# A change to a kernel

A Trainium2 kernel in Tile for eight cores. Each change is traced through the code before it is run; then its result is given, and at the end why.

## The reference

~~~python
import jax
import jax.numpy as jnp
from jax import lax
import numpy as np
D_MODEL = 1024
BATCH = 1
SEQ = 1024
DEPTH = 1
D_LRU = 1024
LRU_BLOCKS = 4
LRU_BLOCK_W = D_LRU // LRU_BLOCKS
CONV_W = 4
LRU_C = 8.0
D_HGRN = 1024
HGRN_EXPAND = 128
HGRN_HEADS = D_HGRN // HGRN_EXPAND
HGRN_DK = HGRN_EXPAND
HGRN_DV = D_HGRN // HGRN_HEADS
CHUNK = 64
D_MIX = D_LRU + D_HGRN
D_IN = 2 * D_LRU + 4 * D_HGRN
EPS = 1e-6
kernel_name = 'hymba_style_rglru_hgrn2_block'
def rmsnorm(x, w):
    xf = x.astype(jnp.float32)
    y = xf * lax.rsqrt(jnp.mean(xf * xf, axis=-1, keepdims=True) + EPS)
    return (y * w.astype(jnp.float32)).astype(x.dtype)
def causal_depthwise_conv(x, w, b):
    seq = x.shape[1]
    xp = jnp.pad(x, ((0, 0), (CONV_W - 1, 0), (0, 0)))
    y = b
    for k in range(CONV_W):
        y = y + w[k] * xp[:, k:k + seq, :]
    return y
def rg_lru(x, w_a, b_a, w_x, b_x, lam):
    bsz, seq, _ = x.shape
    xf = x.astype(jnp.float32)
    xb = xf.reshape(bsz, seq, LRU_BLOCKS, LRU_BLOCK_W)
    r = jax.nn.sigmoid(jnp.einsum('bsnh,nhk->bsnk', xb, w_a.astype(jnp.float32)) + b_a.astype(jnp.float32)).reshape(bsz, seq, D_LRU)
    i = jax.nn.sigmoid(jnp.einsum('bsnh,nhk->bsnk', xb, w_x.astype(jnp.float32)) + b_x.astype(jnp.float32)).reshape(bsz, seq, D_LRU)
    log_a = -LRU_C * r * jax.nn.softplus(-lam.astype(jnp.float32))
    a = jnp.exp(log_a)
    u = jnp.sqrt(-jnp.expm1(2.0 * log_a)) * (i * xf)
    def combine(left, right):
        a_l, h_l = left
        a_r, h_r = right
        return a_l * a_r, a_r * h_l + h_r
    _, h = lax.associative_scan(combine, (a, u), axis=1)
    return h.astype(x.dtype)
def hgrn2_chunked(q, k, v, g):
    bsz, seq = q.shape[0], q.shape[1]
    n_chunks = seq // CHUNK
    def to_chunks(t):
        return t.reshape(bsz, n_chunks, CHUNK, HGRN_HEADS, t.shape[-1]).transpose(1, 0, 3, 2, 4)
    mask = jnp.tril(jnp.ones((CHUNK, CHUNK), dtype=bool))
    def step(state, inp):
        qc, kc, vc, gc = inp
        b = jnp.cumsum(gc, axis=2)
        o_inter = jnp.einsum('bhtk,bhkv->bhtv', qc * jnp.exp(b), state)
        diff = b[:, :, :, None, :] - b[:, :, None, :, :]
        decay = jnp.where(mask[:, :, None], jnp.exp(jnp.minimum(diff, 0.0)), 0.0)
        scores = jnp.einsum('bhtk,bhsk,bhtsk->bhts', qc, kc, decay)
        o_intra = jnp.einsum('bhts,bhsv->bhtv', scores, vc)
        b_last = b[:, :, -1:, :]
        new_state = jnp.exp(b_last[:, :, 0, :, None]) * state + jnp.einsum('bhsk,bhsv->bhkv', kc * jnp.exp(b_last - b), vc)
        return new_state, o_inter + o_intra
    s0 = jnp.zeros((bsz, HGRN_HEADS, HGRN_DK, HGRN_DV), jnp.float32)
    _, o = lax.scan(step, s0, (to_chunks(q), to_chunks(k), to_chunks(v), to_chunks(g)))
    return o.transpose(1, 0, 3, 2, 4).reshape(bsz, seq, HGRN_HEADS, HGRN_DV)
def setup_float32(seed: int = 0) -> dict:
    key = jax.random.key(0)
    ks = jax.random.split(key, 14)
    f32 = jnp.float32
    def nrm(k, shape, scale):
        return scale * jax.random.normal(k, shape, f32)
    x = nrm(ks[0], (BATCH, SEQ, D_MODEL), 1.0)
    pre_norm_w = 1.0 + nrm(ks[1], (DEPTH, D_MODEL), 0.05)
    w_in = nrm(ks[2], (DEPTH, D_MODEL, D_IN), D_MODEL ** -0.5)
    conv_w = nrm(ks[3], (DEPTH, CONV_W, D_LRU), CONV_W ** -0.5)
    conv_b = nrm(ks[4], (DEPTH, D_LRU), 0.01)
    lru_w_a = nrm(ks[5], (DEPTH, LRU_BLOCKS, LRU_BLOCK_W, LRU_BLOCK_W), LRU_BLOCK_W ** -0.5)
    lru_b_a = nrm(ks[6], (DEPTH, LRU_BLOCKS, LRU_BLOCK_W), 0.01)
    lru_w_x = nrm(ks[7], (DEPTH, LRU_BLOCKS, LRU_BLOCK_W, LRU_BLOCK_W), LRU_BLOCK_W ** -0.5)
    lru_b_x = nrm(ks[8], (DEPTH, LRU_BLOCKS, LRU_BLOCK_W), 0.01)
    a_pow_c = jax.random.uniform(ks[9], (DEPTH, D_LRU), f32, 0.9, 0.999)
    s = a_pow_c ** (1.0 / LRU_C)
    lru_lambda = jnp.log(s) - jnp.log1p(-s)
    hgrn_lb_logits = nrm(ks[10], (DEPTH + 1, D_HGRN), 0.1)
    hgrn_gnorm_w = 1.0 + nrm(ks[11], (DEPTH, D_HGRN), 0.05)
    w_out = nrm(ks[12], (DEPTH, D_MIX, D_MODEL), D_MIX ** -0.5)
    post_norm_w = 1.0 + nrm(ks[13], (DEPTH, D_MODEL), 0.05)
    return {'x': x, 'pre_norm_w': pre_norm_w, 'w_in': w_in, 'conv_w': conv_w, 'conv_b': conv_b,
            'lru_w_a': lru_w_a, 'lru_b_a': lru_b_a, 'lru_w_x': lru_w_x, 'lru_b_x': lru_b_x,
            'lru_lambda': lru_lambda, 'hgrn_lb_logits': hgrn_lb_logits, 'hgrn_gnorm_w': hgrn_gnorm_w,
            'w_out': w_out, 'post_norm_w': post_norm_w}
def reference_float32(x, pre_norm_w, w_in, conv_w, conv_b, lru_w_a, lru_b_a, lru_w_x, lru_b_x,
              lru_lambda, hgrn_lb_logits, hgrn_gnorm_w, w_out, post_norm_w):
    bsz, seq, _ = x.shape
    dt = x.dtype
    f32 = jnp.float32
    lower_bounds = jnp.cumsum(jax.nn.softmax(hgrn_lb_logits.astype(f32), axis=0), axis=0)
    split_at = [D_LRU, 2 * D_LRU, 2 * D_LRU + D_HGRN, 2 * D_LRU + 2 * D_HGRN, 2 * D_LRU + 3 * D_HGRN]
    def heads(t):
        return t.reshape(bsz, seq, HGRN_HEADS, -1)
    h = x
    for layer in range(DEPTH):
        u = rmsnorm(h, pre_norm_w[layer])
        p = jnp.einsum('bsd,de->bse', u, w_in[layer])
        lru_x, lru_gate, q, f_raw, v, hgrn_gate = jnp.split(p, split_at, axis=-1)
        xc = causal_depthwise_conv(lru_x, conv_w[layer], conv_b[layer])
        y_lru = rg_lru(xc, lru_w_a[layer], lru_b_a[layer], lru_w_x[layer], lru_b_x[layer],
                       lru_lambda[layer]) * jax.nn.silu(lru_gate)
        lb = lower_bounds[layer]
        f = lb + (1.0 - lb) * jax.nn.sigmoid(f_raw.astype(f32))
        o = hgrn2_chunked(heads(jax.nn.silu(q.astype(f32))), heads(1.0 - f),
                          heads(v.astype(f32)), heads(jnp.log(f)))
        o = rmsnorm(o, hgrn_gnorm_w[layer].reshape(HGRN_HEADS, HGRN_DV)).reshape(bsz, seq, D_HGRN)
        y_hgrn = (o * jax.nn.silu(hgrn_gate.astype(f32))).astype(dt)
        y = jnp.einsum('bsm,md->bsd', jnp.concatenate([y_lru.astype(dt), y_hgrn], axis=-1), w_out[layer])
        h = h + rmsnorm(y, post_norm_w[layer]).astype(dt)
    return h
_drawn_inputs = setup_float32
def setup_float32(seed=0):
    import zlib
    import numpy as np
    out = dict(_drawn_inputs(seed))
    spreads = {}
    factors = {'lru_b_a': 64.0, 'lru_b_x': 49.826, 'hgrn_lb_logits': 6.672}
    for name, (base, spread) in spreads.items():
        noise = np.random.default_rng([zlib.crc32(name.encode()), seed]).standard_normal(out[name].shape)
        drawn = base * np.exp(spread * noise) if base else spread * noise
        out[name] = jnp.asarray(drawn.astype(out[name].dtype))
    for name, factor in factors.items():
        out[name] = (out[name] * factor).astype(out[name].dtype)
    return out
def setup_inputs():
    return {k: jnp.asarray(v).astype(jnp.bfloat16) for k, v in setup_float32(0).items()}
def reference(**inputs):
    out = reference_float32(**{k: v.astype(jnp.float32) for k, v in inputs.items()})
    return jax.tree.map(lambda v: v.astype(jnp.bfloat16), out)
~~~

## The kernel

This version passes the check below.

~~~python
import ml_dtypes
import numpy as np
import concourse.bass as bass
from concourse import mybir
from concourse.libnrt import PhysicalAddress, get_dma_mask_from_physical, logical_to_physical_core_id
BF = mybir.dt.bfloat16
F32 = mybir.dt.float32
AF = mybir.ActivationFunctionType
OP = mybir.AluOpType
GROUPS = [list(range(8))]
EPS = 1e-6
NL = 6
def input_shard_spec():
    ax = ("core_a", "core_b", "hbm")
    return {
        "x": (None, ax, None),
        "hgrn_lb_logits": (None, ax),
        "lru_lambda": (None, ax),
        "hgrn_gnorm_w": (None, ax),
        "lru_b_a": (None, ("core_a", "core_b"), "hbm"),
        "lru_b_x": (None, ("core_a", "core_b"), "hbm"),
    }
def _peer(arm, rank):
    node = arm.node_id_4
    base = arm.logical - arm.logical % 8
    return PhysicalAddress.from_phys(logical_to_physical_core_id(base + rank, node), node_id=node)
def _mask(a, b):
    return get_dma_mask_from_physical(a.phys, b.phys)
def _masks():
    s = np.arange(32)[:, None]
    t = np.arange(32)[None, :]
    m = np.zeros((128, NL, 32), np.float32)
    for lv in range(NL):
        if lv == 0:
            k = (s == t)
        else:
            h = 1 << (lv - 1)
            k = (s // (2 * h) == t // (2 * h)) & ((s // h) % 2 == 0) & ((t // h) % 2 == 1)
        m[:, lv, :] = np.tile(k.astype(np.float32), (4, 1))
    return m
def kernel(tc, ins, outs):
    nc = tc.nc
    out = outs[0]
    x = ins["x"]
    w_in = ins["w_in"]
    pid = nc.partition_id()
    par = pid % 2
    own = pid * 128
    prt = nc.s_assert_within((pid + 1 - par * 2) * 128, 0, 896)
    from contextlib import ExitStack
    with ExitStack() as st:
        cp = st.enter_context(tc.sbuf_pool(name="const", bufs=1))
        wp = st.enter_context(tc.sbuf_pool(name="work", bufs=2))
        cas = st.enter_context(tc.sbuf_pool(name="cas", bufs=14))
        pm = st.enter_context(tc.psum_pool(name="pm", bufs=3))
        psm = st.enter_context(tc.psum_pool(name="psm", bufs=1))
        pmi = st.enter_context(tc.psum_pool(name="pmi", bufs=3))
        xa = cp.tile([128, 1024], BF, name="xa")
        nc.scalar.dma_start(out=xa[:], in_=x[0, :, :])
        prew = cp.tile([128, 1024], BF, name="prew")
        nc.scalar.dma_start(out=prew[:], in_=ins["pre_norm_w"][0:1, :].to_broadcast([128, 1024]))
        pb = cp.tile([128, 16], BF, name="pb")
        nc.gpsimd.memset(pb[:], 0.0)
        ncg = nc.gpsimd
        idt = nc.inline_tensor(np.eye(128).astype(ml_dtypes.bfloat16), name="idt")
        ident = cp.tile([128, 128], BF, name="ident")
        nc.sync.dma_start(out=ident[:], in_=idt[:, :])
        def col(dst, ap):
            (ncg if dst == 8 else nc.sync).dma_start(out=pb[:, dst:dst + 1], in_=ap.unsqueeze(1), allow_slow_non_contiguous=True)
        def late_cols():
            nc.sync.dma_start(out=pb[:, 13:15], in_=ins["hgrn_lb_logits"][:, :].rearrange("k c -> c k"), allow_slow_non_contiguous=True)
            col(12, ins["lru_lambda"][0, :])
            col(10, ins["lru_b_a"][0, :, :].flatten())
            col(11, ins["lru_b_x"][0, :, :].flatten())
            col(15, ins["hgrn_gnorm_w"][0, :])
        cw = ins["conv_w"][0, :, :].rearrange("k c -> c k")
        ncg.dma_start(out=pb[:, 0:4], in_=cw[bass.ds(own, 128), :], allow_slow_non_contiguous=True)
        col(8, ins["conv_b"][0, bass.ds(own, 128)])
        wi = w_in[0, :, :].rearrange("(t p) c -> p t c", p=128)
        goff = {"lx": own, "gate": own + 1024, "q": own + 2048, "f": own + 3072, "v": own + 4096, "hg": own + 5120}
        wsb = {}
        def load_w(g, after=None):
            wsb[g] = cp.tile([128, 8, 128], BF, name="w_" + g)
            i = nc.sync.dma_start(out=wsb[g][:], in_=wi[:, :, bass.ds(goff[g], 128)])
            if after is not None:
                dep(i, after, True)
        def dep(i, j, sync):
            cl = mybir.DependencyClass.Sync if sync else mybir.DependencyClass.NoSync
            tc.add_manual_dep(i.ins, j.ins.name, mybir.DependencyInfo(cl, mybir.DependencyReason.DATA), reason="order")
        ones = cp.tile([128, 128], BF, name="ones")
        nc.vector.memset(ones[:], 1.0 / 128)
        epsb = cp.tile([128, 2], F32, name="epsb")
        nc.vector.memset(epsb[:, 0:1], EPS)
        nc.vector.memset(epsb[:, 1:2], float(np.log(0.5)))
        tiny = cp.tile([128, 1], F32, name="tiny")
        nc.vector.memset(tiny[:], 1e-19)
        for g in ["f", "lx"]:
            load_w(g)
        late_cols()
        wg = {}
        mk = cp.tile([128, NL, 32], mybir.dt.int32, name="mk")
        pairs = cp.tile([128, 128], F32, name="pairs")
        def load_gates(after):
            for g, nm in (("a", "lru_w_a"), ("x", "lru_w_x")):
                wg[g] = cp.tile([128, 2, 128], BF, name="wg_" + g)
                flat = ins[nm][0, :, :, :].rearrange("n h k -> (n h) k")
                dep(nc.sync.dma_start(out=wg[g][:, 0, :], in_=flat[bass.ds(own, 128), bass.ds(par * 128, 128)]), after, True)
                nc.sync.dma_start(out=wg[g][:, 1, :], in_=flat[bass.ds(prt, 128), bass.ds(par * 128, 128)])
            mtab = nc.inline_tensor(_masks().astype(np.int32), name="mtab")
            dep(nc.sync.dma_start(out=mk[:], in_=mtab[:, :, :]), after, True)
        wo = cp.tile([128, 16, 1024], BF, name="wo")
        wpb = cp.tile([128, 512], BF, name="wpb")
        xr = cp.tile([128, 2, 512], BF, name="xr")
        xs = cp.tile([128, 2, 512], BF, name="xs")
        wov = ins["w_out"][0, :, :].rearrange("(t p) c -> p t c", p=128)
        def load_wo(i, after):
            dep(nc.sync.dma_start(out=wo[:, 2 * i:2 * i + 2, :], in_=wov[:, 2 * i:2 * i + 2, :]), after, True)
        def load_late(after):
            pair = np.zeros((128, 128), np.float32)
            for i in range(128):
                for j in range(128):
                    if i % 64 == j % 64:
                        pair[i, j] = 1.0 / 1024
            prt_t = nc.inline_tensor(pair, name="pairt")
            dep(nc.sync.dma_start(out=pairs[:], in_=prt_t[:, :]), after, True)
            for c in range(2):
                dep(nc.sync.dma_start(out=wpb[64 * c:64 * c + 64, :], in_=ins["post_norm_w"][0:1, c * 512:(c + 1) * 512].to_broadcast([64, 512])), after, True)
                for h in range(2):
                    dep(nc.sync.dma_start(out=xs[64 * c:64 * c + 64, h, :], in_=x[0, 64 * h:64 * h + 64, c * 512:(c + 1) * 512]), after, True)
        junk0 = cp.tile([128, 1], F32, name="junk0")
        pf = cp.tile([128, 16], F32, name="pf")
        last = [None]
        def chain(i):
            if last[0] is not None:
                tc.add_manual_dep(i.ins, last[0].ins.name, mybir.DependencyInfo(mybir.DependencyClass.NoSync, mybir.DependencyReason.DATA), reason="act order")
            last[0] = i
            return i
        uT = [cp.tile([128, 8, 2, 128], BF, name=f"uT{i}") for i in range(4)]
        ug = [cp.tile([128, 2, 128], BF, name=f"ug{i}") for i in range(4)]
        lxs = cp.tile([128, 1027], BF, name="lxs")
        XC = [cp.tile([128, 512], BF, name=f"XC{h}") for h in range(2)]
        xco = cp.tile([128, 2, 512], BF, name="xco")
        nc.gpsimd.memset(lxs[:, 0:3], 0.0)
        hs = cp.tile([128, 1024], F32, name="hs")
        S = cp.tile([128, 9, 128], F32, name="S")
        nc.vector.memset(S[:, 0, :], 0.0)
        sfull = [cp.tile([128, 4, 128], BF, name=f"sfull{h}") for h in range(2)]
        for h in range(2):
            nc.vector.memset(sfull[h][:], 0.0)
        Y = [[cp.tile([128, 8, 64], BF, name=f"Y{h}{j}") for j in range(2)] for h in range(2)]
        Yr = [[cp.tile([128, 8, 64], BF, name=f"Yr{h}{j}") for j in range(2)] for h in range(2)]
        og = [cp.tile([128, 512], BF, name=f"og{h}") for h in range(2)]
        dma_gate = [None]
        ug_last = [None]
        xc_last = [None, None]
        k_last = [None]
        OG = [[uT[2 * h + i][:].rearrange("p r d t -> p (r d t)").rearrange("p (r f) -> p r f", r=4) for i in range(2)] for h in range(2)]
        def phase_a():
            ss = wp.tile([128, 2], F32, name="ss")
            junk = wp.tile([128, 1024], BF, name="junk")
            (nc.scalar.preload_act_table_set("natural_log_exp_and_others"))
            (nc.scalar.activation(junk[:, 0:512], xa[:, 0:512], AF.Square, accum_out=ss[:, 0:1]))
            nc.vector.scalar_tensor_tensor(junk[:, 512:1024], xa[:, 512:1024], 1.0, xa[:, 512:1024], OP.mult, OP.mult, accum_out=ss[:, 1:2])
            st_ = wp.tile([128, 1], F32, name="st_")
            nc.vector.tensor_tensor(st_[:], ss[:, 0:1], ss[:, 1:2], OP.add)
            l = wp.tile([128, 2], F32, name="lnx")
            (nc.scalar.activation(l[:, 0:1], st_[:], AF.Ln, bias=epsb[:, 0:1], scale=1.0 / 1024))
            (nc.scalar.activation(l[:, 1:2], l[:, 0:1], AF.Exp, scale=-0.5))
            un = wp.tile([128, 1024], BF, name="un")
            ps = []
            for hf in range(2):
                cs = slice(hf * 512, (hf + 1) * 512)
                nc.vector.scalar_tensor_tensor(un[:, cs], xa[:, cs], l[:, 1:2], prew[:, cs], OP.mult, OP.mult)
                p = pm.tile([128, 4, 128], BF, name="mm")
                ps.append(p)
                for dd in range(4):
                    d = hf * 4 + dd
                    nc.tensor.transpose(p[:, dd, :], un[:, d * 128:(d + 1) * 128], ident[:])
            for i in range(4):
                src = ps[i // 2][:, 2 * (i % 2):2 * (i % 2) + 2, :]
                if i % 2 == 0:
                    nc.vector.tensor_copy(ug[i][:], src)
                else:
                    dma_gate[0] = nc.scalar.activation(ug[i][:], src, AF.Copy)
            for i in range(4):
                inc = cc.remote_dma_broadcast_einops(uT[i][:].rearrange("p r d t -> p r (d t)"), ug[i][:].rearrange("p d t -> p (d t)"), remote_sem=cc.sems[i], repeat="R p f -> S p R f")
                cc.wait_inc(cc.sems[i], inc, acquire=[uT[i][:]])
            p = pm.tile([128, 512], F32, name="mm")
            for i in range(9):
                nc.tensor.matmul(p[:], lhsT=ident[:], rhs=un[:, 0:512], start=True, stop=True)
        def proj_d(p, h, g, i):
            for d in (2 * i, 2 * i + 1):
                nc.tensor.matmul(p[:], lhsT=wsb[g][:, d, :], rhs=uT[i][:, 4 * h:4 * h + 4, d % 2, :], start=(d == 0), stop=(d == 7))
        early = {}
        def proj_early(keys):
            for k in keys:
                early[k] = pm.tile([128, 512], F32, name="mm")
            for i in range(4):
                for k in keys:
                    proj_d(early[k], *k, i)
        def proj(h, g):
            if (h, g) in early:
                return early.pop((h, g))
            p = pm.tile([128, 512], F32, name="mm") if (h, g) != (1, "lx") else pmi.tile([128, 512], F32, name="mi")
            for i in range(4):
                proj_d(p, h, g, i)
            return p
        H = [dict() for _ in range(2)]
        def s_f(h):
            p = proj(h, "f")
            tf = wp.tile([128, 512], F32, name="tf")
            nc.scalar.activation(tf[:], p[:], AF.Tanh, scale=0.5)
            f = wp.tile([128, 512], F32, name="f")
            nc.vector.tensor_scalar(f[:], tf[:], fB, fA, OP.mult, OP.add)
            H[h].update(tf=tf, f=f, Ts=[f])
        def s_k0(h):
            k0 = wp.tile([128, 512], BF, name="k0")
            nc.scalar.activation(k0[:], H[h]['tf'][:], AF.Identity, bias=fB, scale=nfB)
            H[h].update(Ks=[k0])
        def s_t(h, l):
            T2 = wp.tile([128, 512 >> (l + 1)], F32, name=f"T{l}")
            Tv = H[h]['Ts'][l][:].rearrange("p (b two) -> p b two", two=2)
            nc.vector.tensor_tensor(T2[:], Tv[:, :, 0], Tv[:, :, 1], OP.mult)
            H[h]['Ts'].append(T2)
        def s_q(h):
            p = proj(h, "q")
            q = wp.tile([128, 512], BF, name="q")
            nc.scalar.activation(q[:], p[:], AF.Silu)
            H[h].update(q=q)
        def s_q0(h):
            Q = wp.tile([128, 512], BF, name="Q0")
            nc.vector.tensor_tensor(Q[:], H[h]['q'][:], H[h]['f'][:], OP.mult)
            H[h].update(Qs=[Q])
        def s_conv(h):
            p = proj(h, "lx")
            nc.scalar.activation(lxs[:, 3 + h * 512:3 + (h + 1) * 512], p[:], AF.Copy)
            H[h].update(lxp=p)
        def s_acc(h):
            p = H[h]['lxp']
            acc = wp.tile([128, 512], F32, name="acc")
            nc.scalar.activation(acc[:], p[:], AF.Identity, bias=pf[:, 8:9], scale=pf[:, 3:4])
            H[h].update(acc=acc)
        def s_tap(h, kk):
            acc = H[h]['acc']
            b = h * 512
            o = xco[:, h, :] if kk == 0 else acc[:]
            nc.vector.scalar_tensor_tensor(o, lxs[:, b + kk:b + kk + 512], pf[:, kk:kk + 1], acc[:], OP.mult, OP.add)
            H[h].update(xcs=[xco[:, h, :], XC[h][:]])
        def s_p2p(h):
            for arm in tc.SwitchCoreId([mybir.EngineType.Pool]):
                to = _peer(arm, arm.logical % 8 ^ 1)
                cc.remote_dma(XC[h][:], xco[:, h, :], remote_sem=cc.sems[4 + h], pid=to.pnc, routing_id=to.rid, dma_engine_mask=_mask(arm.pa, to))
                cc.wait_inc(cc.sems[4 + h], _mask(to, arm.pa).bit_count(), acquire=[XC[h][:]])
        def s_xr():
            for arm in tc.SwitchCoreId([mybir.EngineType.Pool]):
                me = arm.logical % 8
                for i in range(2):
                    to = _peer(arm, 2 * (me % 4) + i)
                    cc.remote_dma(xr[:, me // 4, :], xs[:, i, :], remote_sem=cc.sems[10], pid=to.pnc, routing_id=to.rid, dma_engine_mask=_mask(arm.pa, to))
                cc.wait_inc(cc.sems[10], sum(_mask(_peer(arm, 4 * h + me // 2), arm.pa).bit_count() for h in range(2)), acquire=[xr[:]])
        def copy(eng, o, i):
            if eng is nc.scalar:
                return eng.activation(o, i, AF.Copy)
            return eng.tensor_copy(o, i)
        def s_v(h, cs=range(4)):
            if 0 in cs:
                H[h]['vp'] = pmi.tile([128, 512], F32, name="mi")
            p = H[h]['vp']
            for c in cs:
                for d in range(8):
                    nc.tensor.matmul(p[:, c * 128:(c + 1) * 128], lhsT=uT[d // 2][:, 4 * h + c, d % 2, :], rhs=wsb["v"][:, d, :], start=(d == 0), stop=(d == 7))
        def s_ve(h, eng):
            p = H[h]['vp']
            v = wp.tile([128, 4, 128], BF, name="v")
            copy(eng, v[:].rearrange("p a b -> p (a b)"), p[:])
            H[h].update(v=v)
        def s_silu(h, g, nm):
            p = proj(h, g)
            t = wp.tile([128, 512], BF, name=nm)
            nc.scalar.activation(t[:], p[:], AF.Silu)
            H[h][nm] = t
        def s_ri(h):
            xcs = H[h]['xcs']
            tr = []
            for g, b in (("a", hba), ("x", hbx)):
                p = pm.tile([128, 512], F32, name="mm")
                for j in range(2):
                    nc.tensor.matmul(p[:], lhsT=wg[g][:, j, :], rhs=xcs[j], start=(j == 0), stop=(j == 1))
                t_ = wp.tile([128, 512], F32, name="t" + g)
                nc.scalar.activation(t_[:], p[:], AF.Tanh, bias=b, scale=0.5)
                tr.append(t_)
            th = wp.tile([128, 512], F32, name="th")
            nc.scalar.activation(th[:], tr[0][:], AF.Tanh, bias=nc1, scale=nc1)
            H[h].update(tr=tr, th=th)
        def s_xi(h):
            xi = wp.tile([128, 512], F32, name="xi")
            nc.gpsimd.tensor_tensor(xi[:], H[h]['tr'][1][:], H[h]['xcs'][0], OP.mult)
            nc.gpsimd.tensor_tensor(xi[:], xi[:], H[h]['xcs'][0], OP.add)
            H[h].update(xi=xi)
        def s_sdg(h):
            sdg = wp.tile([128, 4, 32], BF, name="sdg")
            nc.gpsimd.memset(sdg[:], 0.0)
            H[h].update(sdg=sdg)
        def s_cas(h):
            Ks, Qs = H[h]['Ks'], H[h]['Qs']
            lv_in = [(Ks[0], H[h]['q']), *zip(Ks, Qs)]
            (K, Q), T = lv_in[8], H[h]['Ts'][7]
            sd_ps = psm.tile([128, NL * 128], F32, name="sd")
            sdv = sd_ps[:].rearrange("p (l c t) -> p l c t", l=NL, c=4)
            for lv in range(NL):
                Kl, Ql = lv_in[lv]
                for c in range(4):
                    for g in range(4):
                        o = c * 128 + g * 32
                        nc.tensor.matmul(sdv[32 * g:32 * g + 32, lv, c, :], lhsT=Kl[:, o:o + 32], rhs=Ql[:, o:o + 32], start=True, stop=True, tile_position=(0, 32 * g))
            Kl, Ql = lv_in[6]
            rect = pmi.tile([128, 4, 96], F32, name="mi")
            for c in range(4):
                for g in (0, 2):
                    o = c * 128 + g * 32
                    nc.tensor.matmul(rect[32 * g:32 * g + 32, c, 0:32], lhsT=Kl[:, o:o + 32], rhs=Ql[:, o + 32:o + 64], start=True, stop=True, tile_position=(0, 32 * g))
            Kl, Ql = lv_in[7]
            for c in range(4):
                o = c * 128
                nc.tensor.matmul(rect[0:64, c, 32:96], lhsT=Kl[:, o:o + 64], rhs=Ql[:, o + 64:o + 128], start=True, stop=True)
            H[h].update(Q=Q, K=K, T=T, sf=sfull[h], rect=rect, sdv=sdv)
        def s_rect(h):
            sf, rect = (H[h][n_] for n_ in ('sf', 'rect'))
            nc.scalar.activation(sf[0:32, :, 32:64], rect[0:32, :, 0:32], AF.Copy)
            nc.scalar.activation(sf[64:96, :, 96:128], rect[64:96, :, 0:32], AF.Copy)
            nc.scalar.activation(sf[0:64, :, 64:128], rect[0:64, :, 32:96], AF.Copy)
        def s_cp(h, hooks={}):
            sf, sdv, sdg = (H[h][n_] for n_ in ('sf', 'sdv', 'sdg'))
            for lv in range(NL):
                nc.vector.copy_predicated(sdg[:], mk[:, lv, :].unsqueeze(1).to_broadcast([128, 4, 32]), sdv[:, lv, :, :])
                if lv < 4:
                    s_S(h, lv)
                if lv in hooks:
                    hooks[lv]()
            for g in range(4):
                nc.vector.tensor_copy(sf[32 * g:32 * g + 32, :, 32 * g:32 * g + 32], sdg[32 * g:32 * g + 32, :, :])
        def s_kt(h):
            K = H[h]['Ks'][7]
            kt_ps = pmi.tile([128, 4, 128], BF, name="mi")
            for c in range(4):
                nc.tensor.transpose(kt_ps[:, c, :], K[:, c * 128:(c + 1) * 128], ident[:])
            H[h].update(ktp=kt_ps)
        def s_kte(h, eng):
            kt_ps = H[h]['ktp']
            kt = wp.tile([128, 4, 128], BF, name="kt")
            copy(eng, kt[:], kt_ps[:])
            H[h].update(kt=kt)
        def s_kv(h):
            kt, v = H[h]['kt'], H[h]['v']
            kv = pmi.tile([128, 4, 128], F32, name="mi")
            for c in range(4):
                nc.tensor.matmul(kv[:, c, :], lhsT=kt[:, c, :], rhs=v[:, c, :], start=True, stop=True)
            H[h].update(kv=kv)
        def s_S(h, c):
            T, kv = H[h]['Ts'][7], H[h]['kv']
            if c == 0:
                H[h]['sbf'] = wp.tile([128, 4, 128], BF, name="sbf")
            n = 4 * h + c
            nc.gpsimd.tensor_copy(H[h]['sbf'][:, c, :], S[:, n, :])
            if n < 7:
                nc.vector.scalar_tensor_tensor(S[:, n + 1, :], S[:, n, :], T[:, c:c + 1], kv[:, c, :], OP.mult, OP.add)
        def s_o(h):
            sf, v, sbf, Q = (H[h][n_] for n_ in ('sf', 'v', 'sbf', 'Q'))
            oT = pm.tile([128, 512], F32, name="mm")
            for c in range(4):
                cs = slice(c * 128, (c + 1) * 128)
                nc.tensor.matmul(oT[:, cs], lhsT=v[:, c, :], rhs=sf[:, c, :], start=True, stop=False)
                nc.tensor.matmul(oT[:, cs], lhsT=sbf[:, c, :], rhs=Q[:, cs], start=False, stop=True)
            H[h].update(oT=oT)
        def s_osq(h):
            oT = H[h]['oT']
            osq = wp.tile([128, 512], BF, name="osq")
            nc.scalar.activation(osq[:], oT[:], AF.Square)
            H[h].update(oT=oT, osq=osq)
        def s_a2(h):
            m = wp.tile([128, 512], F32, name="a2")
            nc.scalar.activation(m[:], H[h]['tr'][0][:], AF.Exp, bias=c2, scale=c2)
            H[h].update(m=m)
        def s_m(h):
            m = H[h]['m']
            nc.vector.scalar_tensor_tensor(m[:], m[:], 1.0, H[h]['th'][:], OP.add, OP.mult)
        def s_a(h):
            a = wp.tile([128, 512], F32, name="a")
            nc.scalar.activation(a[:], H[h]['tr'][0][:], AF.Exp, bias=c1, scale=c1)
            H[h].update(a=a)
        def s_lnm(h):
            m = H[h]['m']
            nc.scalar.activation(m[:], m[:], AF.Ln, bias=tiny[:])
            nc.scalar.activation(m[:], m[:], AF.Exp, bias=epsb[:, 1:2], scale=0.5)
        def s_u(h, eng):
            m, xi = H[h]['m'], H[h]['xi']
            eng.tensor_tensor(xi[:], xi[:], m[:], OP.mult)
        def s_scan(h):
            sl = slice(h * 512, (h + 1) * 512)
            a, xi = (H[h][n_] for n_ in ('a', 'xi'))
            nc.vector.tensor_tensor_scan(hs[:, sl], a[:], xi[:], 0.0 if h == 0 else hs[:, 511:512], OP.mult, OP.add)
        def s_Y0(h, eng):
            sl = slice(h * 512, (h + 1) * 512)
            eng.tensor_tensor(Y[h][0][:], hs[:, sl].rearrange("p (s t) -> p s t", s=8), H[h]['gl'][:].rearrange("p (s t) -> p s t", s=8), OP.mult)
        def s_ms(h):
            ms = pmi.tile([128, 512], F32, name="mi")
            nc.tensor.matmul(ms[:], lhsT=ones[:], rhs=H[h]['osq'][:], start=True, stop=True)
            H[h].update(ms=ms)
        def s_ro(h):
            ms = H[h]['ms']
            lo = wp.tile([128, 512], F32, name="lo")
            nc.scalar.activation(lo[:], ms[:], AF.Ln, bias=epsb[:, 0:1])
            nc.scalar.activation(lo[:], lo[:], AF.Exp, scale=-0.5)
            H[h].update(ro=lo)
        def s_on(h):
            on, oT, gh = H[h]['osq'], H[h]['oT'], H[h]['gh']
            nc.vector.tensor_tensor(on[:], oT[:], H[h]['ro'][:], OP.mult)
            H[h].update(on=on)
        def s_ghw(h):
            gh = H[h]['gh']
            nc.scalar.activation(gh[:], gh[:], AF.Copy, scale=pf[:, 15:16])
        def s_Y1(h, eng):
            on, gh = H[h]['on'], H[h]['gh']
            eng.tensor_tensor(Y[h][1][:], on[:].rearrange("p (s t) -> p s t", s=8), gh[:].rearrange("p (s t) -> p s t", s=8), OP.mult)
        def half_views(h, l):
            n = 1 << l
            nb = 512 // (2 * n)
            v4 = lambda a_: a_[:].rearrange("p (b two n) -> p b two n", two=2, n=n)
            Tv = H[h]['Ts'][l][:].rearrange("p (b two) -> p b two", two=2)
            return v4, lambda i: Tv[:, :, i:i + 1].to_broadcast([128, nb, n])
        def step_k(h, l):
            v4, t = half_views(h, l)
            K = H[h]['Ks'][l]
            K2 = cas.tile([128, 512], BF, name="Kc")
            nc.gpsimd.tensor_tensor(v4(K2)[:, :, 0, :], v4(K)[:, :, 0, :], t(1), OP.mult)
            k_last[0] = nc.gpsimd.tensor_copy(v4(K2)[:, :, 1, :], v4(K)[:, :, 1, :])
            H[h]['Ks'].append(K2)
        def step_qm(h, l):
            v4, t = half_views(h, l)
            Q2 = cas.tile([128, 512], BF, name="Qc")
            nc.vector.tensor_tensor(v4(Q2)[:, :, 1, :], v4(H[h]['Qs'][l])[:, :, 1, :], t(0), OP.mult)
            H[h]['Qs'].append(Q2)
        def step_qc(h, l):
            v4, t = half_views(h, l)
            nc.vector.tensor_copy(v4(H[h]['Qs'][l + 1])[:, :, 0, :], v4(H[h]['Qs'][l])[:, :, 0, :])
        def step_q(h, l):
            step_qm(h, l)
            step_qc(h, l)
        def warm(n):
            p = pmi.tile([128, 512], F32, name="mi")
            for _ in range(n):
                nc.tensor.matmul(p[:], lhsT=ident[:], rhs=wo[:, 0, 0:512], start=True, stop=True)
        def exchange(h, j):
            sem = cc.sems[6 + 2 * h + j]
            inc = cc.remote_dma_broadcast_einops(Yr[h][j][:], Y[h][j][:], remote_sem=sem, rearrange="R p S f -> S p R f")
            cc.wait_inc(sem, inc, acquire=[Yr[h][j][:]])
        def op_mm(h, j, rs=range(8)):
            first = 'yps' not in H[h]
            if first:
                H[h]['yps'] = pm.tile([128, 512], F32, name="mm")
                H[h]['n'] = 0
            yps = H[h]['yps']
            for r in rs:
                for c in range(2):
                    nc.tensor.matmul(yps[64 * c:64 * c + 64, :], lhsT=Yr[h][j][:, r, :], rhs=wo[:, j * 8 + r, c * 512:(c + 1) * 512], start=H[h]['n'] == 0, stop=H[h]['n'] == 15, tile_position=(0, 64 * c), skip_group_check=True)
                H[h]['n'] += 1
        def op_post(h):
            yps = H[h]['yps']
            ssy = wp.tile([128, 1], F32, name="ssy")
            junk = wp.tile([128, 1024], BF, name="junk")
            nc.scalar.activation(junk[:, 0:512], yps[:], AF.Square, accum_out=ssy[:])
            mp = pmi.tile([128, 1], F32, name="mi")
            nc.tensor.matmul(mp[:], lhsT=pairs[:], rhs=ssy[:], start=True, stop=True)
            ly = wp.tile([128, 2], F32, name="ly")
            nc.scalar.activation(ly[:, 0:1], mp[:], AF.Ln, bias=epsb[:, 0:1])
            nc.scalar.activation(ly[:, 1:2], ly[:, 0:1], AF.Exp, scale=-0.5)
            yn = wp.tile([128, 512], F32, name="yn")
            nc.vector.scalar_tensor_tensor(yn[:], yps[:], ly[:, 1:2], wpb[:], OP.mult, OP.mult)
            nc.vector.tensor_tensor(og[h][:], yn[:], xr[:, h, :], OP.add)
        def outsend(h, co):
            for arm in tc.SwitchCoreId([mybir.EngineType.Pool]):
                me = arm.logical % 8
                to = _peer(arm, 0)
                if me:
                    co.remote_dma(OG[h][me // 4][:, me % 4, :], og[h][:], remote_sem=co.sems[h], pid=to.pnc, routing_id=to.rid, dma_engine_mask=_mask(arm.pa, to))
                else:
                    co.wait_entry_barrier(synchronizes=[uT[2 * h][:], uT[2 * h + 1][:]])
                    co.wait_inc(co.sems[h], sum(_mask(_peer(arm, r), arm.pa).bit_count() for r in range(1, 8)), acquire=[uT[2 * h][:], uT[2 * h + 1][:]])
            for c in range(2):
                nc.sync.dma_start(out=out[0, h * 512:h * 512 + 64, c * 512:(c + 1) * 512], in_=og[h][64 * c:64 * c + 64, :])
            for i in range(2):
                lo_, hi = (1, 4) if i == 0 else (0, 4)
                for c in range(2):
                    nc.sync.dma_start(out=out[0, h * 512 + 256 * i + 64 * lo_:h * 512 + 256 * (i + 1), c * 512:(c + 1) * 512].rearrange("(r t) c -> t r c", t=64), in_=OG[h][i][64 * c:64 * c + 64, lo_:hi, :])
        st2 = ExitStack()
        cc = st2.enter_context(tc.collective(replica_groups=GROUPS, shared_outs=[t[:] for t in (*uT, *XC, *Yr[0], *Yr[1], xr)], sems=11))
        xc_wait = [None, None]
        st3 = ExitStack()
        st3.enter_context(tc.manual_schedule(engines={mybir.EngineType.PE, mybir.EngineType.Activation, mybir.EngineType.DVE, mybir.EngineType.Pool}))
        phase_a()
        load_w("q", dma_gate[0])
        load_w("gate", dma_gate[0])
        load_w("v", dma_gate[0])
        load_w("hg", dma_gate[0])
        load_gates(dma_gate[0])
        nc.vector.tensor_copy(pf[:, 0:16], pb[:, 0:16])
        dv = cp.tile([128, 12], F32, name="dv")
        sp = cp.tile([128, 1], F32, name="sp")
        (nc.scalar.activation(sp[:], pf[:, 12:13], AF.Softplus, scale=-1.0))
        nc.vector.tensor_scalar(dv[:, 0:1], sp[:], -4.0, None, OP.mult)
        nc.vector.tensor_scalar(dv[:, 1:2], sp[:], 4.0, None, OP.mult)
        nc.vector.tensor_scalar(dv[:, 2:3], sp[:], -8.0, None, OP.mult)
        nc.vector.tensor_scalar(dv[:, 3:5], pf[:, 10:12], 0.5, None, OP.mult)
        ld = cp.tile([128, 2], F32, name="ld")
        (nc.scalar.preload_act_table_set('silu_and_others'))
        nc.vector.tensor_tensor(ld[:, 0:1], pf[:, 13:14], pf[:, 14:15], OP.subtract)
        (nc.scalar.activation(ld[:, 1:2], ld[:, 0:1], AF.Tanh, scale=0.5))
        nc.vector.tensor_scalar(dv[:, 5:6], ld[:, 1:2], 0.25, 0.75, OP.mult, OP.add)
        nc.vector.tensor_scalar(dv[:, 6:7], ld[:, 1:2], -0.25, 0.25, OP.mult, OP.add)
        nc.vector.tensor_scalar(dv[:, 7:8], ld[:, 1:2], 0.25, -0.25, OP.mult, OP.add)
        c1, nc1, c2, hba, hbx, fA, fB, nfB = (dv[:, i:i + 1] for i in range(8))
        PO, DV, AC = nc.gpsimd, nc.vector, nc.scalar
        proj_early([(0, "f"), (1, "f"), (0, "lx")])
        s_f(0)
        s_k0(0)
        for l in range(7):
            s_t(0, l)
        s_f(1)
        s_conv(0)
        s_k0(1)
        s_acc(0)
        s_t(1, 0)
        s_t(1, 1)
        for kk in (2, 1, 0):
            s_tap(0, kk)
        for l in range(5):
            step_k(0, l)
        s_p2p(0)
        for l in range(5, 7):
            step_k(0, l)
        s_conv(1)
        s_acc(1)
        s_q(0)
        s_t(1, 2)
        s_tap(1, 2)
        s_t(1, 3)
        s_q0(0)
        s_tap(1, 1)
        step_qm(0, 0)
        s_t(1, 4)
        step_qc(0, 0)
        s_tap(1, 0)
        step_qm(0, 1)
        s_t(1, 5)
        step_qc(0, 1)
        s_t(1, 6)
        for l in range(2):
            step_k(1, l)
        for i in range(2):
            load_wo(i, k_last[0])
        for l in range(2, 4):
            step_k(1, l)
        s_p2p(1)
        for l in range(4, 7):
            step_k(1, l)
            if l == 4:
                for i in range(2, 8):
                    load_wo(i, k_last[0])
                load_late(k_last[0])
        s_sdg(0)
        s_sdg(1)
        step_q(0, 2)
        s_q(1)
        s_q0(1)
        for l in range(7):
            if l < 4:
                step_qm(0, l + 3)
                step_qm(1, l)
                step_qc(0, l + 3)
                step_qc(1, l)
            else:
                step_q(1, l)
        s_kt(0)
        s_kte(0, AC)
        s_v(0)
        s_ve(0, AC)
        s_silu(0, "gate", "gl")
        s_silu(0, "hg", "gh")
        s_ri(0)
        s_kt(1)
        s_kte(1, AC)
        s_ri(1)
        s_xi(0)
        s_kv(0)
        s_cas(0)
        s_cp(0)
        s_xi(1)
        s_xr()
        s_rect(0)
        s_ghw(0)
        s_silu(1, "gate", "gl")
        s_silu(1, "hg", "gh")
        s_o(0)
        s_osq(0)
        nc.scalar.preload_act_table_set('natural_log_exp_and_others')
        s_v(1, (0, 1))
        s_ms(0)
        s_v(1, (2, 3))
        s_a2(0)
        s_ro(0)
        s_ve(1, DV)
        s_m(0)
        s_cas(1)
        s_kv(1)
        s_lnm(0)
        s_a(0)
        s_a2(1)
        s_rect(1)
        s_a(1)
        s_ghw(1)
        warm(4)
        def y01():
            s_on(0)
            s_Y1(0, DV)
            exchange(0, 1)
        s_cp(1, {1: y01, 4: lambda: s_u(0, DV), 5: lambda: s_m(1)})
        s_scan(0)
        s_Y0(0, PO)
        exchange(0, 0)
        s_o(1)
        s_osq(1)
        s_lnm(1)
        warm(2)
        s_u(1, DV)
        s_scan(1)
        s_Y0(1, PO)
        exchange(1, 0)
        s_ms(1)
        s_ro(1)
        s_on(1)
        s_Y1(1, DV)
        exchange(1, 1)
        op_mm(0, 1)
        op_mm(0, 0)
        op_mm(1, 0, range(4))
        op_post(0)
        op_mm(1, 0, range(4, 8))
        st2.close()
        with tc.collective(replica_groups=GROUPS, shared_outs=[t[:] for t in uT], sems=2, stream='out') as co:
            outsend(0, co)
            op_mm(1, 1)
            op_post(1)
            outsend(1, co)
        st3.close()
~~~

## The check

Each version is built for the chip and then run in the instruction-level simulator with its race detector on. The run must end, and the outputs must be finite and agree with the reference within bounds. A version can fail by a data race, a semaphore race, a deadlock, NaN or inf, wrong values, a read of memory that it has not written, or a refusal by the build. The simulator fills memory that was never written with NaN and refuses most reads of bytes that still belong to an earlier tile. Tile gives a tile its slot at its first write; tiles of one tag take their slots in the order in which the code first writes them, while other ready work may be reordered; a deadlock over slots is found when the kernel is built.

## Change 1, to the kernel above

~~~diff
--- before.py
+++ after.py
@@ -51,6 +51,7 @@
     with ExitStack() as st:
         cp = st.enter_context(tc.sbuf_pool(name="const", bufs=1))
         wp = st.enter_context(tc.sbuf_pool(name="work", bufs=2))
+        w1 = st.enter_context(tc.sbuf_pool(name="work1", bufs=1))
         cas = st.enter_context(tc.sbuf_pool(name="cas", bufs=14))
         pm = st.enter_context(tc.psum_pool(name="pm", bufs=3))
         psm = st.enter_context(tc.psum_pool(name="psm", bufs=1))
@@ -115,18 +116,23 @@
         wov = ins["w_out"][0, :, :].rearrange("(t p) c -> p t c", p=128)
         def load_wo(i, after):
             dep(nc.sync.dma_start(out=wo[:, 2 * i:2 * i + 2, :], in_=wov[:, 2 * i:2 * i + 2, :]), after, True)
+        xsB = cp.tile([128, 2, 2, 256], BF, name="xsB")
+        wpbB = cp.tile([128, 256], BF, name="wpbB")
+        pairsB = cp.tile([128, 128], F32, name="pairsB")
         def load_late(after):
-            pair = np.zeros((128, 128), np.float32)
-            for i in range(128):
-                for j in range(128):
-                    if i % 64 == j % 64:
-                        pair[i, j] = 1.0 / 1024
-            prt_t = nc.inline_tensor(pair, name="pairt")
-            dep(nc.sync.dma_start(out=pairs[:], in_=prt_t[:, :]), after, True)
+            for n_, t in ((64, pairs), (32, pairsB)):
+                k = np.arange(128) % n_
+                tab = nc.inline_tensor((k[:, None] == k[None, :]).astype(np.float32) / 1024, name=f"pairt{n_}")
+                dep(nc.sync.dma_start(out=t[:], in_=tab[:, :]), after, True)
             for c in range(2):
                 dep(nc.sync.dma_start(out=wpb[64 * c:64 * c + 64, :], in_=ins["post_norm_w"][0:1, c * 512:(c + 1) * 512].to_broadcast([64, 512])), after, True)
                 for h in range(2):
                     dep(nc.sync.dma_start(out=xs[64 * c:64 * c + 64, h, :], in_=x[0, 64 * h:64 * h + 64, c * 512:(c + 1) * 512]), after, True)
+            for c in range(4):
+                cs = slice(c * 256, (c + 1) * 256)
+                dep(nc.sync.dma_start(out=wpbB[32 * c:32 * c + 32, :], in_=ins["post_norm_w"][0:1, cs].to_broadcast([32, 256])), after, True)
+                for h in range(2):
+                    dep(nc.sync.dma_start(out=xsB[32 * c:32 * c + 32, h, :, :], in_=x[0, 64 * h:64 * h + 64, cs].rearrange("(p t) f -> t p f", p=2)), after, True)
         junk0 = cp.tile([128, 1], F32, name="junk0")
         pf = cp.tile([128, 16], F32, name="pf")
         last = [None]
@@ -149,15 +155,17 @@
             nc.vector.memset(sfull[h][:], 0.0)
         Y = [[cp.tile([128, 8, 64], BF, name=f"Y{h}{j}") for j in range(2)] for h in range(2)]
         Yr = [[cp.tile([128, 8, 64], BF, name=f"Yr{h}{j}") for j in range(2)] for h in range(2)]
-        og = [cp.tile([128, 512], BF, name=f"og{h}") for h in range(2)]
+        og = [cp.tile([128, 512], BF, name="og0")]
+        ogB = [cp.tile([128, 256], BF, name=f"ogB{p}") for p in range(2)]
         dma_gate = [None]
         ug_last = [None]
         xc_last = [None, None]
         k_last = [None]
         OG = [[uT[2 * h + i][:].rearrange("p r d t -> p (r d t)").rearrange("p (r f) -> p r f", r=4) for i in range(2)] for h in range(2)]
+        OGB = [uT[2 + p][:].rearrange("p r d t -> p (r d t)").rearrange("p (r f) -> p r f", r=8) for p in range(2)]
         def phase_a():
             ss = wp.tile([128, 2], F32, name="ss")
-            junk = wp.tile([128, 1024], BF, name="junk")
+            junk = w1.tile([128, 1024], BF, name="junk")
             (nc.scalar.preload_act_table_set("natural_log_exp_and_others"))
             (nc.scalar.activation(junk[:, 0:512], xa[:, 0:512], AF.Square, accum_out=ss[:, 0:1]))
             nc.vector.scalar_tensor_tensor(junk[:, 512:1024], xa[:, 512:1024], 1.0, xa[:, 512:1024], OP.mult, OP.mult, accum_out=ss[:, 1:2])
@@ -166,7 +174,7 @@
             l = wp.tile([128, 2], F32, name="lnx")
             (nc.scalar.activation(l[:, 0:1], st_[:], AF.Ln, bias=epsb[:, 0:1], scale=1.0 / 1024))
             (nc.scalar.activation(l[:, 1:2], l[:, 0:1], AF.Exp, scale=-0.5))
-            un = wp.tile([128, 1024], BF, name="un")
+            un = w1.tile([128, 1024], BF, name="un")
             ps = []
             for hf in range(2):
                 cs = slice(hf * 512, (hf + 1) * 512)
@@ -256,7 +264,7 @@
                 me = arm.logical % 8
                 for i in range(2):
                     to = _peer(arm, 2 * (me % 4) + i)
-                    cc.remote_dma(xr[:, me // 4, :], xs[:, i, :], remote_sem=cc.sems[10], pid=to.pnc, routing_id=to.rid, dma_engine_mask=_mask(arm.pa, to))
+                    cc.remote_dma(xr[:, me // 4, :], xs[:, i, :] if me < 4 else xsB[:, i, :, :].rearrange("p a f -> p (a f)"), remote_sem=cc.sems[10], pid=to.pnc, routing_id=to.rid, dma_engine_mask=_mask(arm.pa, to))
                 cc.wait_inc(cc.sems[10], sum(_mask(_peer(arm, 4 * h + me // 2), arm.pa).bit_count() for h in range(2)), acquire=[xr[:]])
         def copy(eng, o, i):
             if eng is nc.scalar:
@@ -467,16 +475,52 @@
         def op_post(h):
             yps = H[h]['yps']
             ssy = wp.tile([128, 1], F32, name="ssy")
-            junk = wp.tile([128, 1024], BF, name="junk")
+            junk = w1.tile([128, 1024], BF, name="junk")
             nc.scalar.activation(junk[:, 0:512], yps[:], AF.Square, accum_out=ssy[:])
             mp = pmi.tile([128, 1], F32, name="mi")
             nc.tensor.matmul(mp[:], lhsT=pairs[:], rhs=ssy[:], start=True, stop=True)
             ly = wp.tile([128, 2], F32, name="ly")
             nc.scalar.activation(ly[:, 0:1], mp[:], AF.Ln, bias=epsb[:, 0:1])
             nc.scalar.activation(ly[:, 1:2], ly[:, 0:1], AF.Exp, scale=-0.5)
-            yn = wp.tile([128, 512], F32, name="yn")
+            yn = w1.tile([128, 512], F32, name="yn")
             nc.vector.scalar_tensor_tensor(yn[:], yps[:], ly[:, 1:2], wpb[:], OP.mult, OP.mult)
             nc.vector.tensor_tensor(og[h][:], yn[:], xr[:, h, :], OP.add)
+        def op_mmB(j, p, rs=range(8)):
+            if 'ypsB' not in H[1]:
+                H[1]['ypsB'] = [None, None]
+                H[1]['nB'] = [0, 0]
+            if H[1]['ypsB'][p] is None:
+                H[1]['ypsB'][p] = pm.tile([128, 256], F32, name="mm")
+            yps, n = H[1]['ypsB'][p], H[1]['nB']
+            for r in rs:
+                for c in range(4):
+                    nc.tensor.matmul(yps[32 * c:32 * c + 32, :], lhsT=Yr[1][j][:, r, 32 * p:32 * p + 32], rhs=wo[:, j * 8 + r, c * 256:(c + 1) * 256], start=n[p] == 0, stop=n[p] == 15, tile_position=(0, 32 * c), skip_group_check=True)
+                n[p] += 1
+        def op_postB(p):
+            yps = H[1]['ypsB'][p][:]
+            ssy = wp.tile([128, 1], F32, name="ssy")
+            junk = w1.tile([128, 1024], BF, name="junk")
+            nc.scalar.activation(junk[:, 0:256], yps, AF.Square, accum_out=ssy[:])
+            mp = pmi.tile([128, 1], F32, name="mi")
+            nc.tensor.matmul(mp[:], lhsT=pairsB[:], rhs=ssy[:], start=True, stop=True)
+            ly = wp.tile([128, 2], F32, name="ly")
+            nc.scalar.activation(ly[:, 0:1], mp[:], AF.Ln, bias=epsb[:, 0:1])
+            nc.scalar.activation(ly[:, 1:2], ly[:, 0:1], AF.Exp, scale=-0.5)
+            yn = wp.tile([128, 256], F32, name="ynB")
+            nc.vector.scalar_tensor_tensor(yn[:], yps, ly[:, 1:2], wpbB[:], OP.mult, OP.mult)
+            nc.vector.tensor_tensor(ogB[p][:], yn[:], xr[:, 1, 256 * p:256 * p + 256], OP.add)
+        def outsendB(p, co):
+            tile_ = uT[2 + p]
+            for arm in tc.SwitchCoreId([mybir.EngineType.Pool]):
+                me = arm.logical % 8
+                to = _peer(arm, 0)
+                co.remote_dma(OGB[p][:, me, :], ogB[p][:], remote_sem=co.sems[1 + p], pid=to.pnc, routing_id=to.rid, dma_engine_mask=_mask(arm.pa, to))
+                if me == 0:
+                    co.wait_entry_barrier(synchronizes=[tile_[:]])
+                    co.wait_inc(co.sems[1 + p], sum(_mask(_peer(arm, r), arm.pa).bit_count() for r in range(8)), acquire=[tile_[:]])
+            for c in range(4):
+                eng = nc.scalar if p == 1 and c >= 2 else nc.sync
+                eng.dma_start(out=out[0, 512:1024, c * 256:(c + 1) * 256].rearrange("(r a t) f -> a t r f", r=8, a=2)[p], in_=OGB[p][32 * c:32 * c + 32, :, :])
         def outsend(h, co):
             for arm in tc.SwitchCoreId([mybir.EngineType.Pool]):
                 me = arm.logical % 8
@@ -595,7 +639,6 @@
         s_cas(0)
         s_cp(0)
         s_xi(1)
-        s_xr()
         s_rect(0)
         s_ghw(0)
         s_silu(1, "gate", "gl")
@@ -617,38 +660,43 @@
         s_a2(1)
         s_rect(1)
         s_a(1)
-        s_ghw(1)
         warm(4)
         def y01():
             s_on(0)
             s_Y1(0, DV)
             exchange(0, 1)
-        s_cp(1, {1: y01, 4: lambda: s_u(0, DV), 5: lambda: s_m(1)})
+        s_cp(1, {1: y01, 2: lambda: s_u(0, DV), 3: lambda: s_m(1)})
         s_scan(0)
         s_Y0(0, PO)
         exchange(0, 0)
+        s_xr()
+        s_lnm(1)
         s_o(1)
         s_osq(1)
-        s_lnm(1)
-        warm(2)
+        s_ghw(1)
+        op_mm(0, 1, range(2))
         s_u(1, DV)
+        s_ms(1)
+        s_ro(1)
         s_scan(1)
         s_Y0(1, PO)
-        exchange(1, 0)
-        s_ms(1)
-        s_ro(1)
         s_on(1)
         s_Y1(1, DV)
+        exchange(1, 0)
         exchange(1, 1)
-        op_mm(0, 1)
+        op_mm(0, 1, range(2, 8))
         op_mm(0, 0)
-        op_mm(1, 0, range(4))
+        op_mmB(0, 0)
         op_post(0)
-        op_mm(1, 0, range(4, 8))
+        op_mmB(0, 1)
         st2.close()
-        with tc.collective(replica_groups=GROUPS, shared_outs=[t[:] for t in uT], sems=2, stream='out') as co:
+        with tc.collective(replica_groups=GROUPS, shared_outs=[t[:] for t in uT], sems=3, stream='out') as co:
             outsend(0, co)
-            op_mm(1, 1)
-            op_post(1)
-            outsend(1, co)
+            op_mmB(1, 0)
+            op_mmB(1, 1, range(4))
+            op_postB(0)
+            outsendB(0, co)
+            op_mmB(1, 1, range(4, 8))
+            op_postB(1)
+            outsendB(1, co)
         st3.close()
~~~

### Trace

1. Hunks in order.
 - New pool `w1` (bufs=1).
 - New tiles `xsB`, `wpbB`, `pairsB`. `load_late` builds two pair tables and adds twelve-odd SP loads.
 - `og` shrinks to one tile. New `ogB`, and `OGB` as a view of `uT[2]`, `uT[3]`.
 - `junk`, `un`, `yn` move to `w1`.
 - `s_xr` sends `xsB` from cores 4 to 7.
 - New `op_mmB`, `op_postB`, `outsendB` (tags `mm`, `mi`, `ynB`; sems 1 and 2 of `co`).
 - Schedule: `s_xr`, `s_ghw(1)`, `s_lnm(1)`, `s_ms(1)`, `s_ro(1)`, `exchange(1, 0)` and two hooks move; `warm(2)` goes; `op_mm(0, 1)` is split; `co` has 3 sems.

2. SBUF growth per partition. Added: `xsB` 2048, `wpbB` 512, `pairsB` 512, `ogB` 1024, `ynB` 2×1024, in all 6144 B. Removed: `og1` 1024, one slot each of `junk` 2048, `un` 2048, `yn` 2048, in all 7168 B. The total falls by 1024 B.

3. Do the single-buffer tags lock? `junk` is written in `phase_a`, then `op_post(0)`, then `op_postB(0)` and `(1)`. Each earlier user has finished its accesses long before, or is an ACT instruction ahead in program order. `un` is read last by the nine warming matmuls, and `yn` is now used once. No later tile is needed to release any of them.

4. Tables. `k[:, None] == k[None, :]` with `k = arange % 64` equals the removed loop. With 32 it sums partitions t, 32+t, 64+t, 96+t, the four column groups of one token. The inline names `pairt64` and `pairt32` differ.

5. Residual layout. `xsB[32c:32c+32, h, :, :]` is [32, 2, 256]; the source `(p t) f -> t p f` with 64 rows gives t=32, p=2, f=256. So partition 32c+t, free 256p+f holds token 64h+32p+t, column 256c+f. Core 4+k sends slot i to core 2k+i, into `xr[:, 1, :]`, flattened to [128, 512]. `op_postB(p)` reads `xr[:, 1, 256 * p:256 * p + 256]`: same mapping. The `else` branch is selected by the sender `me >= 4`, and destination row `me // 4` is 1 exactly then, so half 0 keeps the old layout.

6. Moved `s_xr`: is anything read before it? `xr` is first read in `op_post(0)`, later in the code and covered by `acquire=[xr[:]]`. Its wait still expects the two senders 0+me//2 and 4+me//2. Every core sends before it waits, after `exchange(0, 0)`, which is likewise send then wait. No core can hold back another's send by waiting on a later one.

7. `op_mmB` by hand. `op_mmB(0, 0)`: j=0, p=0, n 0 to 7; r=0 has start on c=0..3. The outputs are quadrants 0, 32, 64, 96 of one tile, 256 fp32 = 1 KiB. Would four starts clear each other's bits? The Trainium skill's PSUM page puts the zero region at the bank times the quadrants written, so each start clears only its own quadrant. M=32 fills a quadrant. Then `op_mmB(1, 0)` takes n 8 to 15 with stop at 15. For p=1: 0..7, then 8..11, then 12..15. Weight row `j * 8 + r` and column slice c*256 match. `tile_position=(0, 32 * c)` agrees with the output partition. All four share one row tile, so the row-tile collision does not arise.

8. `op_mm(0, 1, range(2))` leaves `H[0]['n']` at 2; later 2..8 and 8..16 finish it. The intervening `s_ms(1)` writes a `pmi` bank, so the open group's bits survive.

9. `pm` slots (3). Late tiles in order: oT0, oT1, yps0, ypsB0, ypsB1. yps0 takes the slot freed by the gate/hg projections, which ACT has read before `s_osq(0)`. ypsB0 needs oT0, freed by `s_on(0)` in hook 1. ypsB1 needs oT1, freed by `s_on(1)`, which precedes `exchange(1, 0)`. Neither release depends on an instruction behind the waiting matmul.

10. `pmi` slots. v(1), ms(0), rect(1) fill three; kv(1) needs `s_ve(1, DV)`, warm needs `s_ro(0)`, ms(1) needs `s_rect(1)` or a finished one. The dropped `warm(2)` removes one user. The `mp` tiles follow readers already placed on ACT.

11. Could the new order cross-block engines? ACT: lnm(0), a(0), a2(1), rect(1), a(1), lnm(1), osq(1), ghw(1), ro(1). `s_u(0)` in hook 2 needs lnm(0), and `s_m(1)` in hook 3 needs a2(1); both are ahead on ACT and need only `s_m(0)` on DVE. lnm(1) waits on hook 3, and DVE goes on to `sf` copies, from which `s_o(1)` and osq(1) follow. PE waits for `Yr[0][1]` before `s_ms(1)`; that exchange comes from hook 1 on every core, upstream of all this. No cycle appears.

12. Moved scaling: `s_ghw(1)` now follows `s_osq(1)` and still precedes `s_Y1(1, DV)`; `gh` was written by `s_silu`. `on` overwrites `osq` after `s_ms(1)` read it, a tracked dependency.

13. `op_postB` operands. One PSUM input `yps`, the scalar and `wpbB` in SBUF: legal on VectorE. Columns 0:256 of `junk` hold the Square output. Every `wpbB` partition is loaded by c=0..3.

14. `outsendB`: `OGB[p]` is 2048 elements as 8×256. All eight cores send row `me`; core 0 counts r in `range(8)`, itself included, matching the added self-send. Does a send to oneself overwrite `uT[2]` too early? Core 0 already passed `wait_entry_barrier` in `outsend(0)` on the same Pool queue, and the `co` barrier covers all `uT`. The einops broadcasts already deliver to `R` including the sender. How the mask for equal addresses is formed lies outside the printed lines, but the send and the count use the same function on the same pair.

15. Do `outsend(0)` and `outsendB` overlap? `OG[0]` uses `uT[0:2]`, `OGB` uses `uT[2]` and `uT[3]`. Semaphores 0, 1, 2 are separate, with `sems=3`. `og[0]` exists; nothing indexes `og[1]`.

16. Output. `(r a t) f -> a t r f` with 8·2·32 = 512, indexed [p], gives [32, 8, 256], token 512+64r+32p+t, equal to `OGB[p][32c:32c+32]`. The `nc.scalar` DMAs are plain HWDGE copies after ACT's last compute. Other cores read old, written `uT` bytes.

17. Weighing: no fault followed from any step. The riskiest new access is core 0's self-send into `uT[2 + p]`; the earlier `wait_entry_barrier`, with the count over `range(8)`, closes it. The forecast is that the version passes, the residual doubt being the self-addressed mask.

Verdict before the run: it passes the check (chance of passing: 82 in 100).

### Result

The version passed the check.

## Why change 1 passed

A near version gave wrong values:

~~~text
AssertionError: relative error 1.846750e-01 > 2e-2
assert 0.18467499680077376 < 0.02
~~~

From that version to this one:

~~~diff
--- before.py
+++ after.py
@@ -488,13 +488,15 @@
         def op_mmB(j, p, rs=range(8)):
             if 'ypsB' not in H[1]:
-                H[1]['ypsB'] = pm.tile([128, 2, 256], F32, name="mm")
+                H[1]['ypsB'] = [None, None]
                 H[1]['nB'] = [0, 0]
-            yps, n = H[1]['ypsB'], H[1]['nB']
+            if H[1]['ypsB'][p] is None:
+                H[1]['ypsB'][p] = pm.tile([128, 256], F32, name="mm")
+            yps, n = H[1]['ypsB'][p], H[1]['nB']
             for r in rs:
                 for c in range(4):
-                    nc.tensor.matmul(yps[32 * c:32 * c + 32, p, :], lhsT=Yr[1][j][:, r, 32 * p:32 * p + 32], rhs=wo[:, j * 8 + r, c * 256:(c + 1) * 256], start=n[p] == 0, stop=n[p] == 15, tile_position=(0, 32 * c), skip_group_check=True)
+                    nc.tensor.matmul(yps[32 * c:32 * c + 32, :], lhsT=Yr[1][j][:, r, 32 * p:32 * p + 32], rhs=wo[:, j * 8 + r, c * 256:(c + 1) * 256], start=n[p] == 0, stop=n[p] == 15, tile_position=(0, 32 * c), skip_group_check=True)
                 n[p] += 1
         def op_postB(p):
-            yps = H[1]['ypsB'][:, p, :]
+            yps = H[1]['ypsB'][p][:]
             ssy = wp.tile([128, 1], F32, name="ssy")
             junk = w1.tile([128, 1024], BF, name="junk")
@@ -638,5 +640,4 @@
         s_cp(0)
         s_xi(1)
-        s_xr()
         s_rect(0)
         s_ghw(0)
@@ -669,4 +670,5 @@
         s_Y0(0, PO)
         exchange(0, 0)
+        s_xr()
         s_lnm(1)
         s_o(1)
~~~

The riskiest place is the pair of `op_mmB` accumulation groups, which are open together. `op_mmB(0, 0)` issues terms 0 to 7 of p=0. `op_mmB(0, 1)` then opens p=1 with `start=n[p] == 0`, and only afterwards does `op_mmB(1, 0)` add terms 8 to 15 to p=0.

The deciding rule is on the Trainium skill's PSUM page: a start clears the written bits of the whole 2 KiB bank in the quadrants it writes, whichever columns it covers. A later matmul without a start overwrites where the bit is clear.

The near version kept both groups in one bank, `pm.tile([128, 2, 256], F32, name="mm")`, which is 2 × 256 × 4 = 2048 bytes. Both groups write the same four quadrants. The start of p=1 cleared p=0's bits, so the first matmul of `op_mmB(1, 0)` replaced the j=0 sum. Half of the 16 terms were lost for 32 tokens on each core, 256 of 1024. No NaN or race arises. Those tokens come out as finite wrong values, the kind of fault the message reports with `relative error 1.846750e-01`; the message names no instruction.

This version's `H[1]['ypsB'][p] = pm.tile([128, 256], F32, name="mm")` gives each p its own tile, padded to its own bank, so neither start reaches the other group. The moved `s_xr()` changes no value: it issues the same sends later, and in both places it stands before `op_post(0)`, the first reader of `xr`.

The trace in hindsight. The forecast was right. Step 7 carries it only in part: it asks whether the four column groups clear each other and answers with the zero region, but never asks it of p=0 against p=1. Step 9 counts `ypsB0` and `ypsB1` as separate `pm` slots, which is the fact that closes the risk, without linking the two. Step 17 names the self-send as riskiest instead.

Two steps give a false reason for a sound conclusion. Step 6 treats `cc.wait_inc` as a wait that the core executes after its sends. By default it executes nothing and holds no engine: it declares the count, and later accesses to the `acquire=` buffers wait for it, so it could not itself hold back a send in either order. Step 10 ends by placing the readers ahead of the `mp` tiles on ACT, but `kv(1)`, one of the earlier `pmi` users, is read on DVE by `s_S`, and the `warm` tile has no reader; all of these stand earlier in the code, so no lock follows. Step 14 rests on a guess: the self-addressed mask is not printed. The result settles it for the simulator; a chip was not run.

To carry over. When a change splits an accumulation into groups that are open at once, check for each start flag which other open group shares its 2 KiB PSUM bank and quadrants, even where the columns are disjoint.
